# A change to a kernel

A Trainium2 kernel in raw Bass. Each change is traced through the code before it is run; then its result is given, and at the end why.

## The inputs

From the reference program:

~~~python
D_MODEL = 1024
BATCH = 1
SEQ = 256
DEPTH = 2
N_MIXERS = 2
N_Q_HEADS = 8
N_KV_HEADS = 2
HEAD_DIM = D_MODEL // N_Q_HEADS
Q_PER_KV = N_Q_HEADS // N_KV_HEADS
ROT_DIM = HEAD_DIM // 4
ROPE_THETA = 500000.0
WINDOW = 128
BLOCK = 128
D_RNN = 3 * D_MODEL // 2
N_RNN_BLOCKS = 16
RNN_BLOCK_W = D_RNN // N_RNN_BLOCKS
CONV_W = 4
CONV_LEFT = 2
LRU_C = 8.0
D_FF = 4 * D_MODEL
DN_ALPHA = (2.0 * DEPTH) ** 0.25
DN_BETA = (8.0 * DEPTH) ** -0.25
LN_EPS = 1e-5
ADA_INIT = 0.5
N_ATTN_LAYERS = (DEPTH + N_MIXERS - 1) // N_MIXERS
N_RNN_LAYERS = DEPTH // N_MIXERS
DEPTH_2 = 1
GRID_W = 64
CTX_LEN = 256
D_HY = D_MODEL // 4
D_HG = D_MODEL // 2
D_FN = D_MODEL // 4
D_MIX = D_HY + D_HG + D_FN
HY_ORDER = 2
HY_SHORT_CONV = 3
HY_BANDS = 16
HY_EMB_DIM = 1 + 2 * HY_BANDS
HY_FILTER_HIDDEN = 64
HY_DECAY_TARGET = 1e-2
HY_FAST_DECAY_PCT = 0.3
HY_SLOW_DECAY_PCT = 1.5
D_HY_PROJ = (HY_ORDER + 1) * D_HY
HG_HEAD_DIM = 128
HG_HEADS = D_HG // HG_HEAD_DIM
HG_CHUNK = 64
FN_GROUPS = 4
def setup_inputs(seed=0):
    out = dict(first_inputs(seed))
    for name, value in second_inputs(seed + 1).items():
        if name != "x":
            out[name + "_2"] = value
    return out
def setup_inputs(seed=0):
    import zlib
    import numpy as np
    out = dict(_drawn_inputs(seed))
    spreads = {}
    factors = {'attn_sinks': 8.0,
     'rnn_conv_b': 3.234,
     'rnn_b_a': 31.35,
     'rnn_b_x': 27.615,
     'ctx_2': 25.58,
     'c_ctx_2': 8.0,
     'hy_conv_b_2': 4.297,
     'hy_filt_b1_2': 2.976,
     'hy_filt_b2_2': 2.761,
     'hy_bias_2': 2.977,
     'hg_norm_g_2': 2.816,
     'fn_b_2': 8.0,
     'fn_norm_g_2': 2.697,
     'hy_filt_freq_2': 2.799,
     'hy_norm_g_2': 4.267}
    for name, (base, spread) in spreads.items():
        noise = np.random.default_rng([zlib.crc32(name.encode()), seed]).standard_normal(out[name].shape)
        drawn = base * np.exp(spread * noise) if base else spread * noise
        out[name] = __import__('jax').numpy.asarray(drawn.astype(out[name].dtype))
    for name, factor in factors.items():
        out[name] = (out[name] * factor).astype(out[name].dtype)
    return out
~~~

## The kernel

This version passes the check below. Parts that the changes do not touch are left out, as marked.

~~~python
import collections
import math
import numpy as np
import concourse.bass as bass
from concourse import mybir
F32 = mybir.dt.float32
F32R = mybir.dt.float32r
U32 = mybir.dt.uint32
I32 = mybir.dt.int32
ALU = mybir.AluOpType
ACT = mybir.ActivationFunctionType
AX = mybir.AxisListType.X
D, S, P = 1024, 256, 128
# ... lines 14 to 16 left out
NE = 16
# ... lines 18 to 22 left out
RING = 6
# ... lines 24 to 28 left out
def _cols(spec):
    at, out = 0, {}
    for name, n in spec:
        out[name] = (at, at + n)
        at += n
    return out, at
# ... lines 35 to 41 left out
T2COL, T2N = _cols([("dc", 512), ("ds", 512), ("ic", 512), ("is", 512), ("flc", 512), ("fls", 512),
                    ("fcc", 128), ("fcs", 128), ("lmask", 1024), ("iota", 16), ("zf", 256), ("decf", 512), ("decb", 512)])
W_QKV, W_ATT, W_MLP0, W_RNN, W_MLP1, W_IN2, W_OUT2, W_MOE, W_END = 0, 12, 20, 84, 132, 196, 224, 232, 424
# ... lines 45 to 48 left out
RNN_AT = {key: W_RNN + n for n, key in enumerate(RNN_SEQ)}
A2_TURNS = ((0,), (1, 12), (2,), (3, 13), (4, 14), (5, 15), (6, 7), ())
A2_ORDER = [8, 9, 10, 11] + [c for turn in A2_TURNS for c in turn] + list(range(16, 24))
ADA_COL = [2 * j for j in range(48)] + [96 + 2 * j for j in A2_ORDER]
POOL_PIECES = (1, 6, 11)
MOD_FIRST, MOD_LN0, MOD_LN1, MOD_LN2, MOD_CTX, MOD_POS, MOD_MOE = range(7)
MOE_SEQ = [(0, "g", n) for n in range(4)] + [(0, "u", n) for n in range(4)]
# ... lines 56 to 61 stand in the diff
    mlp = "ww" + "wawaww" * 8
    pieces = lambda chunks: "".join(2 * c for c in chunks)
    order = pieces("a" * 8 + "w" * 6 + "a" * 8 + "wa" * 4 + mlp)
    for b in range(NB):
        order += "aa" + "ww" * (b < 14) + "w" * (b >= 3)
    mlp = "ww" + "".join("w" + "a" * (len(turn) > 0) + "w" + "a" * (len(turn) > 1) + "ww" for turn in A2_TURNS)
# ... lines 68 to 70 left out
    for piece in range(2 * N_CHUNKS):
        kind = "p" if piece in POOL_PIECES else order[piece]
        out.append((kind, n[kind]))
        n[kind] += 1
    assert n["w"] == W_END
    return out
STREAM = stream_order()
# ... lines 78 to 96 stand in the diff
    act dve pool
    lam_abs lam_exp silu_c silu_c2 silu_cc ones
    t2 x_high x_low x_add x_next
    qk_out rope_mm rope_ps qk v_out score_mm sc smax exp prob pt_mm pt pv_mm ot
    mean_mm xc sq var_mm root
    relu relu2 h_high h_low
    xp gt xcv gate_mm gate_ps gates ti_read tl scan gelu y_gated
    f_sig sin_mm sin_arg sin filt_mm hs kf_mm kf v_val kc kct_mm kct st_mm st
    q_sig q_out zp g_sig g_out fz conv_done
# ... lines 106 to 112 stand in the diff
        self.nc = nc
        self.total = 53208
        self.base = (nc.sbuf_base + 31) // 32 * 32
        self.at = 0
        view, rounded, place = self.view, self.rounded, self.place
        PS = self.PS = nc.alloc_psum_tensor("ps", [P, 8, 512], F32)
        kt = lambda ap, n=KT: ap.rearrange("p (k t) -> p k t", k=n)
        self.kt = kt
        self.ring = view("ring", place(RING * HALF), RING * HALF)
        self.WH = rounded("w_high", place(SLOTS * HALF), SLOTS * HALF)
        self.WL = rounded("w_low", place(SLOTS * HALF), SLOTS * HALF)
        self.X = kt(view("x", place(2048), 2048))
        aT1, aT2, aC = place(2048), place(2048), place(2048)
        self.T1, self.T2 = kt(view("t_one", aT1, 2048)), kt(view("t_two", aT2, 2048))
        self.CB = view("cond", aC, 2048).rearrange("p (a n) -> p a n", a=2)
        self.MOD = view("mod", place(160), 160)
        self.PAR = view("par", place(PN), PN)
        self.RPAR = view("rpar", place(RN), RN, BW)
        self.ident = view("ident", place(P), P)
        self.ONES = view("ones", place(P), P)
        aM = place(384)
        self.MISC = view("misc", aM, 384)
        self.RS = view("rs", place(512), 512)
        aKF = place(2048)
        self.KF = view("kf", aKF, 2048)
        place(P)
        aX, aXL = place(4096), place(4096)
        self.XH = rounded("x_high", aX, 4096).rearrange("p (s k t) -> p s k t", s=2, k=KT)
        self.XL = rounded("x_low", aXL, 4096).rearrange("p (s k t) -> p s k t", s=2, k=KT)
        aB = self.at
# ... lines 143 to 151 left out
        self.ada_halves = [view("ada_half", aT1 + 1024 * j, 1024) for j in range(2)]
# ... lines 153 to 160 left out
        self.H1 = tuple(rounded("h1_" + n, aB + m * 1024, 1024).rearrange("p (a n) -> p a n", a=2) for m, n in enumerate(("high", "low")))
# ... lines 162 to 171 left out
        self.GT, self.Y = pbt("gt", aB, 4096, NB), pbt("y", aT1, 4096, NB)
# ... lines 173 to 188 left out
        self.HS = view("hs", aT1, 1024).rearrange("p (o b c) -> p o b c", o=2, b=2)
        self.HD = view("hd", aT1 + 1024, 1024).rearrange("p (o b c) -> p o b c", o=2, b=2)
# ... lines 191 to 208 left out
        self.QKP = ((self.QP, self.KP), (view("qp", aT1 + 512, 1024), view("kp", aTab2 + T2COL["decf"][0], 1024)))
# ... lines 210 to 214 left out
        self.ONEHOT = view("onehot", aB + 7168, 2 * CAP).rearrange("p (b s) -> p b s", b=2)
        self.SCAT = view("scat", aB + 8448, 1280).rearrange("p (i t) -> p i t", i=5)
        self.ROUT = view("rout", aB + 9728, 1024)
        self.MTAB = view("moe_tab", aB + 10752, MN)
        self.SGe, self.HE = (view(n, aX + 5120 + m * 1024, 1024).rearrange("p (a n) -> p a n", a=2) for m, n in enumerate(("sge", "he")))
# ... lines 220 to 225 stand in the diff
        return a
    def view(self, name, a, n, p=P):
        assert a + n <= self.total
        lo = a // 8 * 8
        return self.nc.alloc_sbuf_tensor_at(f"{name}_{lo}_{n}", [p, a + n - lo], F32, offset=self.base + 4 * lo)[:, a - lo:]
# ... lines 231 to 244 left out
    def piece(self, c):
# ... lines 246 to 252 left out
class Order:
    def __init__(self, engine, own):
        self.engine, self.own, self.sem, self.counts = engine, own, None, {}
    def __call__(self, op, *a, inc=None, **k):
        if self.sem is not None:
            self.engine.wait_ge(self.sem, self.counts[self.sem])
        self.sem = inc or self.own
        self.counts[self.sem] = self.counts.get(self.sem, 0) + 1
        return op(*a, **k).then_inc(self.sem, 1)
def load_program(nc, m, s, arrived, stream, moe, outT):
    sp = nc.sync
    groups = {}
    for c in range(2 * N_CHUNKS):
        if c >= RING:
            kind, n = STREAM[c - RING]
            if kind == "w" and WHOLE[n]:
                sp.wait_ge(s.used, n + 1)
            elif kind == "w":
                sp.wait_ge(s.w_low, split_upto(n + 1))
            elif kind == "a":
                sp.wait_ge(s.ada, n + 1)
            else:
                sp.wait_ge(s.ada_pool, n + 1)
        if c < N_STATIC:
            sp.dma_start(m.piece(c), stream[c]).then_inc(arrived[c % RING], 16)
            continue
# ... lines 279 to 289 stand in the diff
        sp.dma_start(outT[:, 4 * half:4 * half + 4, :], m.X[:, 4 * half:4 * half + 4, :]).then_inc(s.out, 16)
    sp.wait_ge(s.out, 32)
def tensor_program(nc, m, s, arrived):
    pe, PS = nc.tensor, m.PS
    def mm(out, stationary, moving, start, stop):
        return pe.matmul(out, stationary, moving, start=start, stop=stop, skip_group_check=True)
    def mm3(out, left, right, start, stop):
        mm(out, left[0], right[0], start, False)
        mm(out, left[0], right[1], False, False)
        return mm(out, left[1], right[0], False, stop)
    def weight(w, lo, n=P, p=P):
        return m.high(w, lo, n, p), m.low(w, lo, n, p)
    def pair(hl, *ix):
        return hl[0][ix], hl[1][ix]
    def out_tile(w, out, src, x_low=None, order=range(KT)):
        pe.wait_ge(s.w_low, split_upto(w + 1))
        for k in order:
            if x_low is not None and k % 2 == 0:
                pe.wait_ge(s.x_low, x_low + k // 2)
            ins = mm3(out, weight(w, k * P), pair(src, slice(None), k), k == order[0], k == order[-1])
        ins.then_inc(s.used, 1)
    def whole(w):
        c = W_AT[w]
        pe.wait_ge(arrived[c % RING], 16 * (c // RING + 1))
        return m.piece(c)
    def second_product(w, src_half, first, p=P):
        pe.wait_ge(s.w_low, split_upto(w + 1))
        for k in range(KT):
            ins = mm3(PS[:, 4 + k // 2, (k % 2) * 256:(k % 2 + 1) * 256], weight(w, k * P, P, p), src_half, first and k % 2 == 0, False)
        ins.then_inc(s.used, 1)
    XIN = (m.XH[:, 0], m.XL[:, 0])
    pe.wait_ge(s.ones, 1)
    for n2 in range(5):
        bank = n2 % 2
        if n2 >= 2:
            pe.wait_ge(s.qk_out, n2 - 1)
        for j in range(2):
            out_tile(W_QKV + 2 * n2 + j, PS[:, bank, j * 256:(j + 1) * 256], XIN, x_splits(MOD_FIRST) + 1 if n2 == 0 and j == 0 else None)
# ... lines 328 to 332 left out
        mm(PS[0:32, 2 + bank, :], m.tab("roper", 32), m.QK[0:32, 2 * n2:2 * n2 + 2, :], True, True).then_inc(s.rope_mm, 1)
    pe.wait_ge(s.qk_out, 5)
    for half in range(2):
        w = W_QKV + 10 + half
        pe.wait_ge(s.w_low, split_upto(w + 1))
        for b in range(2):
            for k in range(4):
                kk = 4 * half + k
                ins = mm3(PS[:, b, 0:256], pair(XIN, slice(None), kk, slice(b * P, (b + 1) * P)), weight(w, k * 256, 256), kk == 0, kk == KT - 1)
        ins.then_inc(s.used, 1)
# ... lines 343 to 373 left out
    def project(w0, src, order=range(KT), there=None):
        for n2 in range(4):
            for j in range(2):
                w = w0 + 2 * n2 + j
                out = PS[:, 4 + n2, j * 256:(j + 1) * 256]
                if there is None or w > w0:
                    out_tile(w, out, src, None, order)
                    continue
                pe.wait_ge(s.w_low, split_upto(w + 1))
                for k in order:
                    pe.wait_ge(s.mix_low, there[k])
                    ins = mm3(out, weight(w, k * P), pair(src, slice(None), k), k == order[0], k == order[-1])
                ins.then_inc(s.used, 1)
    pe.wait_ge(s.ot, 4)
    for n in range(KT):
        piece = whole(W_ATT + n)
        for k in range(KT):
            ins = mm(PS[:, 4 + n // 2, (n % 2) * 256:(n % 2 + 1) * 256], piece[:, k * P:(k + 1) * P], m.OT[:, k, :], k == 0, k == KT - 1)
        ins.then_inc(s.used, 1)
    def layer_norm(r):
        for k in range(KT):
            pe.wait_ge(s.x_add, 8 * r + k + 1)
# ... lines 396 to 408 left out
    def mlp(w0, t0, turns, x_low):
        for i in range(turns):
# ... lines 411 to 416 left out
            for a in range(2):
                pe.wait_ge(s.h_low, 2 * t + a + 1)
                for j in range(2):
                    second_product(w0 + 8 * i + 4 + 2 * a + j, pair(m.H1, slice(None), a, slice(j * 256, (j + 1) * 256)), t % 8 == 0 and a == 0 and j == 0)
# ... lines 421 to 423 left out
    def z_of(b):
        bank = b % 2
        if b >= 2:
            pe.wait_ge(s.gt, b - 1)
        for j in range(2):
            piece = whole(RNN_AT["z", b, j])
# ... lines 430 to 433 left out
            ins.then_inc(s.used, 1)
# ... lines 435 to 445 left out
    def out_of(b):
        piece = whole(RNN_AT["o", b, 0])
# ... lines 448 to 450 left out
        ins.then_inc(s.used, 1)
# ... lines 452 to 490 left out
    for t in range(8):
        bank = t % 4
# ... lines 493 to 500 left out
        ins.then_inc(s.used, 1)
# ... lines 502 to 504 left out
    for half in range(4):
# ... lines 506 to 512 left out
        ins.then_inc(s.used, 1)
# ... lines 514 to 529 left out
        ins = pe.transpose(PS[:, 4 + n // 4, (n % 4) * P:(n % 4 + 1) * P], m.KC[:, n // 2, (n % 2) * P:(n % 2 + 1) * P], m.ident)
# ... lines 531 to 544 left out
    def levels():
# ... lines 546 to 577 left out
        for half in range(2):
            ins = mm(PS[:, 6 + half, :], m.ONES, m.QP[:, half * 512:(half + 1) * 512], True, True)
        ins.then_inc(s.sum_mm, 1)
        yield
    def hyena_and_fourier():
        for o in range(2):
# ... lines 584 to 596 left out
            for r, tb in enumerate(("dc", "ds")):
# ... lines 598 to 604 left out
            for n in range(2):
                for r, tb in enumerate(("ic", "is")):
# ... lines 607 to 615 left out
        for b in range(2):
            for n in range(2):
                for r, tb in enumerate(("fcc", "fcs")):
# ... lines 619 to 623 left out
        for n in range(2):
            for r, tb in enumerate(("flc", "fls")):
# ... lines 626 to 648 left out
    for b in range(2):
        for k in range(KT):
            ins = mm(PS[:, 4 + b, 0:NE], m.T2[:, k, b * P:(b + 1) * P], m.par("rw", k * NE, NE), k == 0, k == KT - 1)
# ... lines 652 to 673 left out
        ins = mm(PS[:, 2, b * P:(b + 1) * P], m.ONES, m.DIAG[:, b, :], True, True)
# ... lines 675 to 680 left out
    def other_tokens():
        for k in range(KT):
            pe.wait_ge(s.xg_low, 4 if k < 4 else k + 1)
            for b in range(2):
                ins = mm(PS[:, 4 + k % 4, 0:CAP - 256], m.XT[:, b, k * P:(k + 1) * P], m.ONEHOT[:, b, 256:CAP], b == 0, b == 1)
            ins.then_inc(s.xg_mm, 1)
    def hidden(p, kind, n):
        w = MOE_AT[p, kind, n]
        pe.wait_ge(s.w_low, split_upto(w + 1))
        for a, tile in enumerate(tiles_of(p)):
# ... lines 691 to 706 stand in the diff
            pe.wait_ge(s.cw, 1)
        for n in range(4):
            hidden(p, "u", n)
    def turn(p):
        for a in range(len(tiles_of(p))):
            pe.wait_ge(s.h, tiles_upto(p - 1) + a + 1)
            for k in range(4):
# ... lines 714 to 749 stand in the diff
    for r in range(4):
        scatter(3, r)
    square_sums(SQ_END, m.MEAN, m.T2, KT)
def scalar_program(nc, m, s, arrived, cvec, par, rpar, xT, tab, ident_d, gw, ctxT, posT, tab2, fpar, moe_tab):
    act, PS = nc.scalar, m.PS
    op = Order(act, s.act)
    split = [0]
    def A(out, in_, func, inc=None, **k):
        op(act.activation, out, in_, func, inc=inc, **k)
    def high_upto(w):
        while split[0] < split_upto(min(w, W_END)):
            n = SPLIT[split[0]]
            c = W_AT[n]
            act.wait_ge(arrived[c % RING], 16 * (c // RING + 1))
            if split[0] >= SLOTS:
                act.wait_ge(s.used, SPLIT[split[0] - SLOTS] + 1)
            A(m.high(n), m.piece(c), ACT.Copy, s.w_high)
            split[0] += 1
# ... lines 768 to 774 left out
    A(m.CB[:, 0, :], m.CB[:, 0, :], ACT.Silu, s.silu_c)
# ... lines 776 to 778 left out
    for n, piece in enumerate(POOL_PIECES):
        half = m.ada_halves[n % 2]
        act.wait_ge(s.ada_pool, n + 1)
        A(half, half, ACT.Copy, s.ada_half, accum_out=m.MOD[:, piece:piece + 1])
    act.wait_ge(s.in_par, 16)
    def modulated(n, s_=0):
        for p in range(4):
            act.wait_ge(s.t2, 4 * n + p + 1)
            A(m.XH[:, s_, 2 * p:2 * p + 2, :], m.T2[:, 2 * p:2 * p + 2, :], ACT.Copy, s.x_high)
# ... lines 788 to 794 left out
        A(dst, src, ACT.Sqrt, s.root, scale=scale, bias=m.par(eps))
    modulated(MOD_FIRST)
    high_upto(4)
    for n2 in range(5):
        high_upto(min(W_QKV + 2 * n2 + 5, W_ATT))
        act.wait_ge(s.used, W_QKV + 2 * n2 + 2)
        A(m.QK[:, 2 * n2:2 * n2 + 2, :], PS[:, n2 % 2, :].rearrange("p (n t) -> p n t", n=2), ACT.Copy, s.qk_out)
    high_upto(W_ATT)
    act.wait_ge(s.in_c2, 16)
    A(m.CB[:, 1, :], m.CB[:, 1, :], ACT.Silu, s.silu_c2)
    act.wait_ge(s.used, W_ATT)
    A(m.VT, PS[:, 0:2, 0:256], ACT.Copy, s.v_out)
# ... lines 807 to 814 left out
    def attend(n):
        g, b = batches[n]
        act.wait_ge(s.pt_mm, n + 1)
        A(m.PT[:, n % 2, :, :, :], PS[:, 6:8, :].rearrange("p b (h k q) -> p (b h) k q", h=2, k=2), ACT.Copy, s.pt)
        act.wait_ge(s.pv_mm, n + 1)
        A(m.OT[:, 4 * g:4 * g + 4, b * P:(b + 1) * P], PS[:, n, :].rearrange("p (h q) -> p h q", h=4), ACT.Copy, s.ot)
# ... lines 821 to 825 left out
    high_upto(W_MLP0 + 4)
    def mlp(w0, t0, turns):
        for i in range(turns):
            t, w = t0 + i, w0 + 8 * i
            high_upto(w + 5)
            for a in range(2):
                act.wait_ge(s.used, w + 2 * a + 2)
# ... lines 833 to 836 left out
                A(m.H1[0][:, a, :], m.R2[:, a, :], ACT.Copy, s.h_high)
                high_upto(w + 7)
            high_upto(w + 12)
# ... lines 840 to 846 left out
    def z_of(b):
        bank = b % 2
        act.wait_ge(s.used, RNN_AT["z", b, 1] + 1)
# ... lines 850 to 853 left out
        A(m.XP[:, bank, 2:258], PS[0:BW, bank, 0:256], ACT.Copy)
        A(m.GT[:, b, :], PS[0:BW, bank, 256:512], ACT.Copy, s.gt)
    def gates_of(b):
        g, j, par = (b // 2) % 2, b % 2, b % 2
        act.wait_ge(s.gate_mm, b + 1)
        for d in range(2):
# ... lines 860 to 867 left out
            A(m.AA[:, g, j, d, :], m.TA[:, par, d, :], ACT.Exp, s.gates if d else None, scale=m.cs2[:, cc:cc + 1], bias=m.cs2[:, cc:cc + 1])
    def scan_pair(gi):
        g, pair = gi % 2, slice(2 * gi, 2 * gi + 2)
        A(m.TL[:, g, :, :, :], m.TL[:, g, :, :, :], ACT.Sqrt, s.tl, scale=0.25)
        A(m.GT[:, pair, :], m.GT[:, pair, :], ACT.Gelu_apprx_tanh, s.gelu)
# ... lines 873 to 883 left out
    high_upto(W_MLP1 + 4)
    act.wait_ge(s.in_cc, 16)
    A(m.CB[:, 0, :], m.CB[:, 0, :], ACT.Silu, s.silu_cc)
# ... lines 887 to 892 left out
    def rms_rows(src, n, sq, norm, eps_count, ready, sums=None):
        for k in range(0, n, 2):
            if ready is not None:
                act.wait_ge(ready[0], ready[1] + k * ready[2] // 2)
            A(sq[:, k:k + 2, :], src[:, k:k + 2, :], ACT.Square, s.sq)
        root(eps_count, m.RSTD, m.VAR if sums is None else sums, 1.0 / norm, "eps6")
# ... lines 899 to 912 left out
    def filters(step):
# ... lines 914 to 917 left out
        elif step >= 6:
            o = step - 6
            for r in range(2):
                act.wait_ge(s.kf_mm, 2 * o + r + 1)
                A(m.KFv[:, o, r, :, :], PS[:, 4 + 2 * o + r, :].rearrange("p (f c) -> p f c", f=2), ACT.Copy, s.kf)
    filters_after = {1: (0,), 2: (1,), 3: (2,), 4: (3,), 5: (4, 5), 6: (6, 7)}
    for t in range(8):
        high_upto(W_IN2 + t + 4)
        act.wait_ge(s.used, W_IN2 + t + 1)
        A(m.Fg[:, t, :], PS[:, t % 4, :], ACT.Sigmoid, s.f_sig)
        for step in filters_after.get(t, ()):
            filters(step)
    high_upto(W_IN2 + 15)
    act.wait_ge(s.used, W_IN2 + 12)
    for b in range(4):
        A(m.Vv[:, b, :], PS[:, 4 + b, :], ACT.Copy, s.v_val)
    w = W_IN2 + 12
    for n in range(2):
        high_upto(w + 2 * n + 5)
        act.wait_ge(s.used, w + 2 * n + 2)
        A(m.SG[:, n, :], PS[:, n, :], ACT.Sigmoid, s.q_sig)
    for n in range(3):
        high_upto(w + 4 + 2 * n + 5)
        act.wait_ge(s.used, w + 4 + 2 * n + 2)
        A(m.ZP[:, 2 * n:2 * n + 2, 1:257], PS[:, 2 + n % 2, :].rearrange("p (n t) -> p n t", n=2), ACT.Copy, s.zp)
    act.wait_ge(s.kct_mm, 1)
    for b in range(4):
        A(m.KCT[:, 4 * b:4 * b + 4, :], PS[:, 4 + b, :].rearrange("p (n d) -> p n d", n=4), ACT.Copy, s.kct)
    act.wait_ge(s.st_mm, 1)
    A(m.ST[:, :, :], PS[:, 4:6, :].rearrange("p b (n v) -> p (b n) v", n=4), ACT.Copy, s.st)
    for n in range(2):
        high_upto(w + 10 + 2 * n + 5)
        act.wait_ge(s.used, w + 10 + 2 * n + 2)
        act.wait_ge(s.q_out, 2)
        A(m.SG[:, n, :], PS[:, n, :], ACT.Sigmoid, s.g_sig)
    high_upto(W_OUT2 + 4)
    act.wait_ge(s.used, W_OUT2)
    A(m.FZ[:, :, :], PS[:, 3, :].rearrange("p (n t) -> p n t", n=2), ACT.Copy, s.fz)
    h4 = lambda ap: ap.rearrange("p (h t) -> p h t", h=4)
    A(h4(m.PF), m.Fg[:, 0:4, 0:S], ACT.Copy, s.pf_set)
    act.wait_ge(s.sb_set, 1)
    A(h4(m.SBk), m.Fg[:, 4:8, 0:S], ACT.Copy, s.pf_set)
    def levels():
# ... lines 961 to 973 left out
        for h in range(4):
            act.wait_ge(s.out_copy, 2 + h)
            A(m.MXS[0][:, 2 + h:3 + h, :], m.T1[:, 2 + h:3 + h, :], ACT.Copy, s.mix_high)
    def hyena_and_fourier():
        for o in range(2):
# ... lines 979 to 981 left out
            A(m.VT2[:, :, :], PS[:, 0, :].rearrange("p (b c) -> p b c", b=2), ACT.Copy, s.vt2)
# ... lines 983 to 991 left out
        for r in range(2):
            A(m.FA[:, r, :], PS[:, r, :], ACT.Copy, s.fa)
# ... lines 994 to 996 left out
        A(m.FY[:, :, :], PS[:, 2, :].rearrange("p (n t) -> p n t", n=2), ACT.Copy, s.fy)
# ... lines 998 to 1008 left out
    A(m.MXS[0][:, 0:2, :], m.T1[:, 0:2, :], ACT.Copy, s.mix_high)
    A(m.MXS[0][:, 6:8, :], m.T1[:, 6:8, :], ACT.Copy, s.mix_high)
    high_upto(W_MOE)
    rms_rows(m.X, KT, m.T2, D, 9, (s.x_add, 34, 2))
# ... lines 1013 to 1015 left out
    for b in range(2):
        A(PR[:, b, :], PS[:, 4 + b, 0:NE], ACT.Exp, s.rexp, bias=st[:, b:b + 1], accum_out=st[:, 2 + b:3 + b])
    for b in range(2):
        act.wait_ge(s.xt_mm, b + 1)
        A(m.XT[:, b, :], PS[:, 2 * b:2 * b + 2, :].rearrange("p c n -> p (c n)"), ACT.Copy, s.xt)
    for r in range(4):
        act.wait_ge(s.xg_mm, r + 1)
        A(m.XGH[:, 2 * r:2 * r + 2, 0:256], PS[:, 4 + r, :].rearrange("p (k s) -> p k s", k=2), ACT.Copy, s.xg_high)
        high_upto(W_MOE + r + 1)
# ... lines 1025 to 1041 stand in the diff
    for k in range(KT):
# ... lines 1043 to 1059 stand in the diff
    op = Order(pool, s.pool)
    op(pool.memset, m.ONES, 1.0, inc=s.ones)
    pool.wait_ge(s.silu_c, 1)
    for n, c in enumerate(POOL_PIECES):
        pool.wait_ge(arrived[c % RING], 16 * (c // RING + 1))
        if n >= 2:
            pool.wait_ge(s.ada_half, n - 1)
        op(pool.tensor_tensor, m.ada_halves[n % 2], m.piece(c), m.CB[:, 0, :], ALU.mult, inc=s.ada_pool)
# ... lines 1068 to 1078 left out
    pool.wait_ge(s.used, W_OUT2)
# ... lines 1080 to 1082 left out
    op(pool.memset, m.PBk, 1.0, inc=s.pb_set)
# ... lines 1084 to 1093 left out
        op(pool.tensor_tensor, right(kp), right(m.KBx), right(m.PBk), ALU.mult, inc=s.kp)
def vector_program(nc, m, s, arrived):
    vv, PS = nc.vector, m.PS
    op = Order(vv, s.dve)
    low, ada = [0], [0]
    def low_upto(w):
        while low[0] < split_upto(min(w, W_END)):
            n = SPLIT[low[0]]
            vv.wait_ge(s.w_high, low[0] + 1)
            op(vv.tensor_tensor, m.low(n), m.piece(W_AT[n]), m.high(n).bitcast(F32), ALU.subtract, inc=s.w_low)
            low[0] += 1
    def modulation(junk, conds=((0, 0),), only=range(2), last=True):
        for j in only:
            c = ADA_AT[2 * ada[0] + j]
            vv.wait_ge(arrived[c % RING], 16 * (c // RING + 1))
            for n, (v, off) in enumerate(conds):
                col = ADA_COL[ada[0]] + off + j
                op(vv.tensor_tensor_reduce, junk, m.piece(c), m.CB[:, v, :], 1.0, 0.0, ALU.mult, ALU.add, m.MOD[:, col:col + 1],
# ... lines 1112 to 1114 left out
    def bias(a, n, name, j):
        op(vv.tensor_tensor, m.MOD[:, a:a + n], m.MOD[:, a:a + n], m.par(name, j, n), ALU.add)
# ... lines 1117 to 1122 left out
    def low_part(n, p, s_):
        vv.wait_ge(s.x_high, x_splits(n) + p + 1)
        k = slice(2 * p, 2 * p + 2)
        op(vv.tensor_tensor, m.XL[:, s_, k, :], m.T2[:, k, :], m.XH[:, s_, k, :].bitcast(F32), ALU.subtract, inc=s.x_low)
    def add_branch(n, y, g):
        op(vv.scalar_tensor_tensor, m.X[:, n, :], y, g, m.X[:, n, :], ALU.mult, ALU.add, inc=s.x_add)
    def project(w0, gcols):
        for n2 in range(4):
            low_upto(min(w0 + 2 * n2 + 5, W_MOE))
            vv.wait_ge(s.used, w0 + 2 * n2 + 2)
            for j in range(2):
                n = 2 * n2 + j
                add_branch(n, PS[:, 4 + n2, j * 256:(j + 1) * 256], gcols[:, n:n + 1])
    def evacuate(w_end, gcols):
        vv.wait_ge(s.used, w_end)
        for n in range(KT):
            add_branch(n, PS[:, 4 + n // 2, (n % 2) * 256:(n % 2 + 1) * 256], gcols[:, n:n + 1])
# ... lines 1140 to 1142 left out
    def layer_norm(r, n_root, scale, shift, nxt_alpha):
# ... lines 1144 to 1147 left out
        for k in range(0, KT, 2):
            op(vv.tensor_tensor, m.T1[:, k:k + 2, :], m.X[:, k:k + 2, :], mean.unsqueeze(1).broadcast_to([P, 2, S]), ALU.subtract, inc=s.xc)
# ... lines 1150 to 1152 left out
        if scale is not None:
            op(vv.tensor_scalar, combo[:, 40:48], m.MOD[:, scale:scale + 8], 1.0, None, ALU.add)
            op(vv.tensor_tensor, gm, lg, combo[:, 40:48], ALU.mult)
            op(vv.tensor_tensor, bm, lb, combo[:, 40:48], ALU.mult)
            op(vv.tensor_tensor, bm, bm, m.MOD[:, shift:shift + 8], ALU.add)
# ... lines 1158 to 1160 left out
        if scale is not None:
# ... lines 1162 to 1167 left out
    def modulate_norm(n, xnorm, gname, shift, scale, s_=0):
        sc2 = m.combo[:, 0:8]
        op(vv.tensor_scalar, sc2, m.MOD[:, scale:scale + 8], 1.0, None, ALU.add)
        op(vv.tensor_tensor, sc2, sc2, m.par(gname, 0, 8), ALU.mult)
        return modulated(n, xnorm, sc2, m.MOD[:, shift:shift + 8], s_)
# ... lines 1173 to 1176 left out
    op(vv.tensor_tensor, t1, t0, lam, ALU.min, inc=s.lam_abs)
# ... lines 1178 to 1195 left out
        modulation(m.junk, only=[n for n in range(2) if 2 * j + n not in POOL_PIECES])
# ... lines 1197 to 1212 left out
        op(vv.tensor_tensor, qk, qk, rt, ALU.add, inc=s.qk)
# ... lines 1214 to 1245 left out
    for n2 in range(4):
        modulation(m.junk)
        vv.wait_ge(s.used, W_ATT + 2 * n2 + 2)
# ... lines 1249 to 1252 left out
    def conditions():
        col = ADA_COL[ada[0]]
# ... lines 1255 to 1299 left out
    def gates_of(b):
        g, j = (b // 2) % 2, b % 2
        AA, W2 = m.AA[:, g, j, :, :], m.W2[:, g, j, :, :]
        vv.wait_ge(s.gates, b + 1)
        op(vv.scalar_tensor_tensor, W2, m.TI[:, j, :, :], 1.0, m.XCV[:, b % 4, :].unsqueeze(1).broadcast_to([BW, 2, S]), ALU.add, ALU.mult, inc=s.ti_read)
        op(vv.scalar_tensor_tensor, W2, AA, 1.0, W2, ALU.add, ALU.mult)
    def scan_pair(gi):
# ... lines 1307 to 1312 left out
        pair = slice(2 * gi, 2 * gi + 2)
# ... lines 1314 to 1400 left out
    def context(step):
        if step == 0:
            vv.wait_ge(s.used, W_IN2 + 12)
# ... lines 1404 to 1436 left out
    vv.wait_ge(s.used, W_OUT2)
# ... lines 1438 to 1455 left out
    def levels():
# ... lines 1457 to 1482 left out
        op(vv.tensor_tensor, m.KP, m.Q, m.SBk, ALU.mult, inc=s.out_q)
# ... lines 1484 to 1489 left out
        for h in range(4):
            hs = slice(h * S, (h + 1) * S)
# ... lines 1492 to 1494 left out
            to_output(h + 1, slice(2 + h, 3 + h))
    def hyena_and_fourier():
        for o in range(2):
# ... lines 1498 to 1506 left out
            op(vv.tensor_tensor, m.YSp[:, 0, :], m.M1, m.M2, ALU.subtract)
# ... lines 1508 to 1535 left out
    to_output(5, slice(0, 2))
    to_output(6, slice(6, 8))
    bias(128, 16, "ada_b2", 32)
    project(W_OUT2, m.MOD[:, 112:120])
    rms_rows(9, m.X[:, :, :], m.T1[:, :, :])
    modulate_norm(MOD_MOE, m.T1, "n2g", 120, 128)
    ROUT = m.ROUT
# ... lines 1543 to 1547 left out
    def first_max(val, n, onehot, top, tmp, inc=None):
# ... lines 1549 to 1553 left out
        op(vv.tensor_tensor, onehot, tmp, top.unsqueeze(2).broadcast_to([P, 2, n]), ALU.is_equal, inc=inc)
    vv.wait_ge(s.rlogit, 1)
    op(vv.tensor_reduce, st[:, 0:2], PS[:, 4:6, 0:NE], AX, ALU.max)
# ... lines 1557 to 1559 left out
    op(vv.tensor_tensor, PR, PR, st[:, 4:6].unsqueeze(2).broadcast_to([P, 2, NE]), ALU.mult)
    op(vv.tensor_tensor, SE, PR, m.par("rb", 0, 16).unsqueeze(1).broadcast_to([P, 2, NE]), ALU.add)
    g4 = ROUT[:, 64:96].rearrange("p (g e) -> p g e", e=4)
    pairs = [(g4[:, :, 0:4:2], g4[:, :, 1:4:2]), (g4[:, :, 0:2], g4[:, :, 2:4]), (g4[:, :, 0:2], g4[:, :, 3:1:-1])]
    for j, (one, two) in enumerate(pairs):
# ... lines 1565 to 1581 left out
    op(vv.scalar_tensor_tensor, key, PS[:, 6, 0:4], 4.0, iota4, ALU.mult, ALU.subtract)
# ... lines 1583 to 1588 left out
    place = ROUT[:, 832:840].rearrange("p (b g) -> p b g", b=2)
    op(vv.scalar_tensor_tensor, base, rank, 1.0, rank, ALU.min, ALU.add)
    op(vv.scalar_tensor_tensor, place, base.unsqueeze(1).broadcast_to([P, 2, 4]), float(P), PS[:, 6, 4:12].rearrange("p (b g) -> p b g", b=2), ALU.mult, ALU.add)
    op(vv.tensor_tensor, place, place, GO, ALU.mult)
    op(vv.tensor_reduce, dest, place, AX, ALU.add)
# ... lines 1594 to 1597 left out
    first_max(ML, NE, EX, st[:, 34:36], TM)
    op(vv.scalar_tensor_tensor, ML, EX, -3e30, ML, ALU.mult, ALU.add)
    first_max(ML, NE, E2, st[:, 36:38], TM)
# ... lines 1601 to 1604 left out
    op(vv.tensor_tensor, EX, EX, st[:, 40:42].unsqueeze(2).broadcast_to([P, 2, NE]), ALU.mult)
    for b in range(2):
        op(vv.tensor_reduce, ROUT[:, 848 + 4 * b:852 + 4 * b], EX[:, b, :].rearrange("p (g j) -> p j g", g=4), AX, ALU.add, inc=s.comb_w if b else None)
    for r in range(4):
        vv.wait_ge(s.xg_high, r + 1)
        op(vv.tensor_tensor, m.XGL[:, 2 * r:2 * r + 2, 0:256], PS[:, 4 + r, :].rearrange("p (k s) -> p k s", k=2), m.XGH[:, 2 * r:2 * r + 2, 0:256].bitcast(F32), ALU.subtract, inc=s.xg_low)
        low_upto(W_MOE + r + 1)
    vv.wait_ge(s.db_mm, 1)
    for i in range(5):
        op(vv.tensor_scalar, m.SCAT[:, i, :], PS[:, 2, 0:256], m.mtab("mine")[:, i:i + 1], None, ALU.is_equal, inc=s.scat)
# ... lines 1615 to 1660 stand in the diff
    for k in range(KT):
        op(vv.tensor_scalar, m.X[:, k, :], m.T1[:, k, :], m.par("fing", k), None, ALU.mult, inc=s.final)
def build(nc, stream, xT, ctxT, posT, cvec, par, rpar, fpar, ident_d, tab, tab2, moe_tab, gw, moe, outT):
    m = Mem(nc)
    s = Sems(*[nc.alloc_semaphore(n) for n in Sems._fields])
# ... lines 1666 to 1671 left out
def tables():
# ... lines 1673 to 1698 left out
    blk = lambda m: m.reshape(2, P, S).transpose(1, 0, 2).reshape(P, 512)
    out["dc"], out["ds"] = blk(np.cos(th)), blk(np.sin(th))
    out["ic"], out["is"] = blk(np.cos(th).T / 256.0), blk(np.sin(th).T / 256.0)
    fl = 2 * np.pi * (np.outer(t, t) % S) / S
    out["flc"], out["fls"] = blk(np.cos(fl) / 16.0), blk(np.sin(fl) / 16.0)
# ... lines 1704 to 1709 left out
    out["decf"] = blk(dec)
    decb = dec.copy()
    decb[0] = 0.0
    out["decb"] = blk(decb)
# ... lines 1714 to 1732 left out
def kernel(**inputs):
    import concourse.bacc as bacc
    from concourse.bass_utils import run_bass_kernel_spmd as run
    I = {k: np.asarray(v) for k, v in inputs.items()}
# ... lines 1737 to 1764 left out
    rnn = np.stack([rnn_in[b, j] if kind == "z" else rnn_out[b] for kind, b, j in RNN_SEQ])
# ... lines 1766 to 1770 left out
    for e in range(NE):
# ... lines 1772 to 1778 left out
    stream = np.stack([weights[n] if kind == "w" else next(adas) for kind, n in STREAM[:N_STATIC]])
# ... lines 1780 to 1785 left out
    par = {"ada_b": cols(I["ada_b"]), "ada_b2": cols(I["ada_b_2"]), "ln_g": cols(I["ln_g"]), "ln_b": cols(I["ln_b"]),
# ... lines 1787 to 1790 left out
           "rw": I["router_w_2"].reshape(KT, P, NE).transpose(1, 0, 2).reshape(P, KT * NE),
# ... lines 1792 to 1807 left out
~~~

## The check

Each version is built for the chip and then run in the instruction-level simulator with its race detector on. The run must end, and the outputs must be finite and agree with the reference within bounds. A version can fail by a data race, a semaphore race, a deadlock, NaN or inf, wrong values, a read of memory that it has not written, or a refusal by the build. The simulator fills memory that was never written with NaN and refuses most reads of bytes that still belong to an earlier tile.

## Change 1, to the kernel above

~~~diff
--- before.py
+++ after.py
@@ -56,6 +56,9 @@
 for _p in range(16):
     MOE_SEQ += [(q, kind, n) for q, kind in ((_p + 1, "g"), (_p, "d"), (_p + 1, "u")) if q < 16 for n in range(4)]
 MOE_AT = {key: W_MOE + n for n, key in enumerate(MOE_SEQ)}
+EXPERTS = ((0, 0), (1, 0), (1, 1), (1, 2), (0, 1), (1, 3), (2, 0), (2, 1), (0, 2), (2, 2), (2, 3), (3, 0), (0, 3), (3, 1), (3, 2), (3, 3))
+SCATTERS = {7: 1, 12: 2, 14: 0}
+SCATTER_ORDER = (1, 2, 0, 3)
 MCOL, MN = _cols([("tri", 128), ("slot", CAP), ("mine", 5)])
 SQ_LN, SQ_CTX, SQ_POS, SQ_HY, SQ_FN, SQ_MOE, SQ_END = (0, 4, 8, 16), 12, 20, 24, 25, 26, 30
 def stream_order():
@@ -78,19 +81,22 @@
 W_AT = [c for c, (kind, _) in enumerate(STREAM) if kind == "w"]
 ADA_AT = [c for c, (kind, _) in enumerate(STREAM) if kind != "w"]
 WHOLE = [W_ATT <= w < W_MLP0 or W_RNN <= w < W_MLP1 for w in range(W_END)]
+for _p in range(16):
+    WHOLE[MOE_AT[_p, "d", 3]] = EXPERTS[_p][0] > 0
 SPLIT = [w for w in range(W_END) if not WHOLE[w]]
 def x_splits(n):
     return 4 * (n - (n > MOD_LN1))
 def split_upto(w):
     return w - sum(WHOLE[:w])
 X_MOE = 40
-Y_BANK = (4, 4, 6, 4)
 def tiles_of(p):
-    return (0, 1) if p < 4 else (p // 4 + 1,)
+    return group_tiles(EXPERTS[p][0])
+def group_tiles(i):
+    return (0, 1) if i == 0 else (i + 1,)
+def singles_upto(p):
+    return sum(EXPERTS[q][0] > 0 for q in range(p + 1))
 def tiles_upto(p):
     return sum(len(tiles_of(q)) for q in range(p + 1))
-def y_at(i):
-    return 0 if i == 0 else i % 2
 Sems = collections.namedtuple("Sems", """
     x_pos in_rnn in_c in_par in_x in_att in_c2 in_cc in_gw in_late in_filt in_sel out
     w_high w_low used ada ada_pool ada_half
@@ -106,7 +112,7 @@
     pf_set sb_set pb_set kp qp level_mm level_upd picked out_q out_mm out_sq out_copy sum_mm out_rt mix_high mix_low
     hy_tr vt2 dft_mm dft inv_mm yv mixed fa_mm fa fl_mm fy fn_mm fnz
     rlogit rmax rexp go cnt order onehot diag comb_w cw_mm cw db_mm scat xt_mm xt xg_mm xg_high xg_low
-    sig silu h ht_mm e_high e_low y_out sc_mm final
+    silu h ht_mm e_high e_whole e_low y_out y_add sc_mm final
 """)
 class Mem:
     def __init__(self, nc):
@@ -220,6 +226,7 @@
         self.HB = tuple(rounded("he_" + n, a, 1024).rearrange("p (a k s) -> p a k s", a=2, k=4) for n, a in (("high", aX + 7168), ("low", aC)))
         self.DIAG = view("diag", aC + 1024, 256).rearrange("p (b t) -> p b t", b=2)
         self.YE = view("y_experts", aKF, 2048).rearrange("p (a d) -> p a d", a=2)
+        self.HW, self.YS = view("he_whole", aT1, 128), view("y_single", aT1 + 1024, 1024)
     def place(self, n):
         a = self.at
         self.at += n
@@ -279,11 +286,11 @@
         place, kind, n = MOE_SEQ[c - N_STATIC]
         if c == N_STATIC:
             sp.wait_ge(s.order, 1)
-        if place % 4 == 0 and (kind, n) == ("g", 0):
-            i = place // 4
+        i, j = EXPERTS[place]
+        if j == 0 and (kind, n) == ("g", 0):
             groups[i] = nc.values_load(m.ROUT[0:1, 824 + i:825 + i].bitcast(I32), engines=[mybir.EngineType.SP], min_val=0, max_val=NG - 1,
                                        skip_runtime_bounds_check_because="the vector engine clamps it to 0 to 3")
-        row = groups[place // 4] * 48 + (12 * (place % 4) + 4 * "gud".index(kind) + n)
+        row = groups[i] * 48 + (12 * j + 4 * "gud".index(kind) + n)
         sp.dma_start(m.piece(c), moe[row]).then_inc(arrived[c % RING], 16)
     for half in range(2):
         sp.wait_ge(s.final, 4 * half + 4)
@@ -691,16 +698,23 @@
             for k in (2 * n, 2 * n + 1):
                 if p == 0 and kind == "g" and a == 0 and k % 2 == 0:
                     pe.wait_ge(s.xg_low, n + 1)
+                if p == 1 and kind == "g":
+                    pe.wait_ge(s.xg_low, 4 + k + 1)
                 slots = slice(tile * P, (tile + 1) * P)
                 ins = mm3(PS[:, (0 if kind == "g" else 2) + a, :], (m.XGH[:, k, slots], m.XGL[:, k, slots]), weight(w, (k % 2) * 512, 512), k == 0, k == KT - 1)
         ins.then_inc(s.used, 1)
     def gate(p, first, last):
         if first == 0 and p > 0:
             pe.wait_ge(s.silu, tiles_upto(p - 1))
+            if EXPERTS[p][0] == 0:
+                if p == 4:
+                    pe.wait_ge(s.y_out, 2)
+                else:
+                    pe.wait_ge(s.y_add, p // 2 - 2)
         for n in range(first, last):
             hidden(p, "g", n)
-            if p >= 5 and p % 4 == 1:
-                scatter(p // 4 - 1, n)
+            if p in SCATTERS:
+                scatter(SCATTERS[p], n)
     def up(p):
         if p == 0:
             pe.wait_ge(s.scat, 5)
@@ -714,36 +728,57 @@
                 ins = pe.transpose(PS[:, 2 + a, k * P:(k + 1) * P], m.HE[:, a, k * P:(k + 1) * P], m.ident)
             ins.then_inc(s.ht_mm, 1)
     def down(p):
-        i, j = p // 4, p % 4
-        if j == 0 and i > 0:
-            pe.wait_ge(s.y_out, (0, 2, 2, 3)[i])
+        i, j = EXPERTS[p]
+        if j == 0 and i >= 2:
+            pe.wait_ge(s.y_out, i + 1)
         for n in range(4):
             w = MOE_AT[p, "d", n]
+            if i > 0 and n == 3:
+                piece = whole(w)
+                pe.wait_ge(s.e_whole, singles_upto(p))
+                for half in range(2):
+                    ins = mm(PS[:, 4 + half, :], m.HW, piece[:, half * 512:(half + 1) * 512], False, j == 3)
+                ins.then_inc(s.used, 1)
+                continue
             pe.wait_ge(s.w_low, split_upto(w + 1))
             for a in range(len(tiles_of(p))):
                 if n == 0:
                     pe.wait_ge(s.e_low, tiles_upto(p - 1) + a + 1)
                 for half in range(2):
-                    ins = mm3(PS[:, Y_BANK[i] + 2 * a + half, :], pair(m.HB, slice(None), a, n), weight(w, half * 512, 512), j == 0 and n == 0, j == 3 and n == 3)
+                    if i == 0:
+                        bank, start, stop = (6 + half, 1 + 2 * half)[a], n == 0, n == 3
+                    else:
+                        bank, start, stop = 4 + half, j == 0 and n == 0, False
+                    ins = mm3(PS[:, bank, :], pair(m.HB, slice(None), a, n), weight(w, half * 512, 512), start, stop)
             ins.then_inc(s.used, 1)
     def scatter(i, r):
-        tiles = tiles_of(4 * i)
-        pe.wait_ge(s.y_out, i + 2)
-        if r >= 2 or i > 0:
-            pe.wait_ge(s.x_add, X_MOE + 8 * i + 2 * (r - 2) + 2)
+        at = SCATTER_ORDER.index(i)
+        if i == 0:
+            pe.wait_ge(s.y_add, 6)
+        else:
+            pe.wait_ge(s.y_out, i + 2)
+            if i < 3:
+                pe.wait_ge(s.y_add, 2 * i)
+        if r >= 2 or at > 0:
+            pe.wait_ge(s.x_add, X_MOE + 8 * at + 2 * (r - 2) + 2)
         for d in (2 * r, 2 * r + 1):
-            for a, tile in enumerate(tiles):
-                ins = mm(PS[:, 1 + 2 * (r % 2), (d % 2) * 256:(d % 2 + 1) * 256], m.YE[:, y_at(i) + a, d * P:(d + 1) * P], m.SCAT[:, tile, :], a == 0, a == len(tiles) - 1)
+            out, blk = PS[:, 6 + r % 2, (d % 2) * 256:(d % 2 + 1) * 256], slice(d * P, (d + 1) * P)
+            if i == 0:
+                mm(out, m.YE[:, 0, blk], m.SCAT[:, 0, :], True, False)
+                ins = mm(out, m.YE[:, 1, blk], m.SCAT[:, 1, :], False, True)
+            else:
+                ins = mm(out, m.YS[:, blk], m.SCAT[:, i + 1, :], True, True)
         ins.then_inc(s.sc_mm, 1)
     gate(0, 0, 4)
     up(0)
     other_tokens()
     for p in range(NE):
         if p < NE - 1:
-            gate(p + 1, 0, 1)
+            head = 1 if EXPERTS[p + 1][0] == 0 else 2
+            gate(p + 1, 0, head)
         turn(p)
         if p < NE - 1:
-            gate(p + 1, 1, 4)
+            gate(p + 1, head, 4)
         down(p)
         if p < NE - 1:
             up(p + 1)
@@ -1025,17 +1060,28 @@
     def signs(p):
         for a in range(len(tiles_of(p))):
             act.wait_ge(s.used, MOE_AT[p, "g", 3] + 1)
-            A(m.SGe[:, a, :], PS[:, a, :], ACT.Sigmoid, s.sig)
+            if p > 0:
+                act.wait_ge(s.h, tiles_upto(p - 1))
+            A(m.SGe[:, a, :], PS[:, a, :], ACT.Silu, s.silu)
     def turned(p):
+        quarters = 4 if EXPERTS[p][0] == 0 else 3
         for a in range(len(tiles_of(p))):
             act.wait_ge(s.ht_mm, tiles_upto(p - 1) + a + 1)
-            A(m.HB[0][:, a, :, :], PS[:, 2 + a, :].rearrange("p (k s) -> p k s", k=4), ACT.Copy, s.e_high)
-    def results(i):
-        act.wait_ge(s.used, MOE_AT[4 * i + 3, "d", 3] + 1)
-        if i >= 2:
-            act.wait_ge(s.sc_mm, 4 * (i - 1))
-        for a in range(len(tiles_of(4 * i))):
-            A(m.YE[:, y_at(i) + a, :], PS[:, Y_BANK[i] + 2 * a:Y_BANK[i] + 2 * a + 2, :].rearrange("p c n -> p (c n)"), ACT.Copy, s.y_out)
+            A(m.HB[0][:, a, 0:quarters, :], PS[:, 2 + a, 0:quarters * P].rearrange("p (k s) -> p k s", k=quarters), ACT.Copy, s.e_high)
+        if quarters == 3:
+            A(m.HW, PS[:, 2, 3 * P:4 * P], ACT.Copy, s.e_whole)
+    def results(p):
+        i, j = EXPERTS[p]
+        if (i, j) == (0, 0):
+            act.wait_ge(s.used, MOE_AT[p, "d", 3] + 1)
+            A(m.YE[:, 0, :], PS[:, 6:8, :].rearrange("p c n -> p (c n)"), ACT.Copy, s.y_out)
+            for c in range(2):
+                A(m.YE[:, 1, c * 512:(c + 1) * 512], PS[:, 1 + 2 * c, :], ACT.Copy, s.y_out if c else None)
+        elif i > 0 and j == 3:
+            act.wait_ge(s.used, MOE_AT[p, "d", 3] + 1)
+            if i >= 2:
+                act.wait_ge(s.sc_mm, 4 * (i - 1))
+            A(m.YS, PS[:, 4:6, :].rearrange("p c n -> p (c n)"), ACT.Copy, s.y_out)
     high_upto(W_MOE + 8)
     signs(0)
     high_upto(W_MOE + 12)
@@ -1043,17 +1089,14 @@
         act.wait_ge(s.xg_mm, 4 + k + 1)
         A(m.XGH[:, k, 256:CAP], PS[:, 4 + k % 4, 0:CAP - 256], ACT.Copy, s.xg_high)
     for p in range(NE):
-        w = MOE_AT.get((p + 1, "g", 0), W_END)
-        high_upto(w + (5 if p < 4 else 3))
+        w = MOE_AT[p, "d", 0] - 4
+        high_upto(w + 5)
         turned(p)
         if p < NE - 1:
-            high_upto(w + (8 if p < 4 else 6))
+            high_upto(w + 8)
             signs(p + 1)
-            high_upto(w + 10)
-        if p % 4 == 3:
-            results(p // 4)
-        if p < 4:
-            high_upto(w + 12)
+        high_upto(w + 12)
+        results(p)
     rms_rows(m.X, KT, m.T2, D, 10, (s.x_add, X_MOE + 26, 2), m.MEAN)
 def pool_program(nc, m, s, arrived):
     pool = nc.gpsimd
@@ -1615,46 +1658,58 @@
     vv.wait_ge(s.cw_mm, 1)
     CW = ROUT[:, 864:884]
     op(vv.tensor_copy, CW, PS[:, 3, 0:20], inc=s.cw)
-    def gates(p):
-        for a in range(len(tiles_of(p))):
-            vv.wait_ge(s.sig, tiles_upto(p - 1) + a + 1)
-            op(vv.tensor_tensor, m.SGe[:, a, :], m.SGe[:, a, :], PS[:, a, :], ALU.mult, inc=s.silu)
     def products(p):
         vv.wait_ge(s.used, MOE_AT[p, "u", 3] + 1)
         for a, tile in enumerate(tiles_of(p)):
-            op(vv.scalar_tensor_tensor, m.HE[:, a, :], m.SGe[:, a, :], CW[:, 4 * tile + p % 4:4 * tile + p % 4 + 1], PS[:, 2 + a, :], ALU.mult, ALU.mult, inc=s.h)
+            vv.wait_ge(s.silu, tiles_upto(p - 1) + a + 1)
+            if p > 0:
+                vv.wait_ge(s.ht_mm, tiles_upto(p - 1))
+            col = 4 * tile + EXPERTS[p][1]
+            op(vv.scalar_tensor_tensor, m.HE[:, a, :], m.SGe[:, a, :], CW[:, col:col + 1], PS[:, 2 + a, :], ALU.mult, ALU.mult, inc=s.h)
     def turned(p):
+        quarters = 4 if EXPERTS[p][0] == 0 else 3
         for a in range(len(tiles_of(p))):
             vv.wait_ge(s.e_high, tiles_upto(p - 1) + a + 1)
-            op(vv.tensor_tensor, m.HB[1][:, a, :, :], PS[:, 2 + a, :].rearrange("p (k s) -> p k s", k=4), m.HB[0][:, a, :, :].bitcast(F32), ALU.subtract, inc=s.e_low)
+            op(vv.tensor_tensor, m.HB[1][:, a, 0:quarters, :], PS[:, 2 + a, 0:quarters * P].rearrange("p (k s) -> p k s", k=quarters),
+               m.HB[0][:, a, 0:quarters, :].bitcast(F32), ALU.subtract, inc=s.e_low)
+    def sums(p):
+        if EXPERTS[p][0] == 0 and EXPERTS[p][1] > 0:
+            vv.wait_ge(s.used, MOE_AT[p, "d", 3] + 1)
+            vv.wait_ge(s.y_out, 2)
+            op(vv.tensor_tensor, m.YE[:, 0, :], m.YE[:, 0, :], PS[:, 6:8, :].rearrange("p c n -> p (c n)"), ALU.add, inc=s.y_add)
+            for c in range(2):
+                half = m.YE[:, 1, c * 512:(c + 1) * 512]
+                op(vv.tensor_tensor, half, half, PS[:, 1 + 2 * c, :], ALU.add, inc=s.y_add if c else None)
     def results(i, r):
-        vv.wait_ge(s.sc_mm, 4 * i + r + 1)
+        vv.wait_ge(s.sc_mm, 4 * SCATTER_ORDER.index(i) + r + 1)
         for d in (2 * r, 2 * r + 1):
-            add_branch(d, PS[:, 1 + 2 * (r % 2), (d % 2) * 256:(d % 2 + 1) * 256], m.MOD[:, 136 + d:137 + d])
-    low_upto(W_MOE + 8)
-    gates(0)
+            add_branch(d, PS[:, 6 + r % 2, (d % 2) * 256:(d % 2 + 1) * 256], m.MOD[:, 136 + d:137 + d])
     low_upto(W_MOE + 12)
     products(0)
     for k in range(KT):
         vv.wait_ge(s.xg_high, 4 + k + 1)
         op(vv.tensor_tensor, m.XGL[:, k, 256:CAP], PS[:, 4 + k % 4, 0:CAP - 256], m.XGH[:, k, 256:CAP].bitcast(F32), ALU.subtract, inc=s.xg_low)
     for p in range(NE):
-        w = MOE_AT.get((p + 1, "g", 0), W_END)
+        w = MOE_AT[p, "d", 0] - 4
+        back = SCATTERS.get(p + 1)
         if p > 0:
-            low_upto(w + (4 if p < 4 else 1))
+            low_upto(w + 3)
             products(p)
-        low_upto(w + (5 if p < 4 else 3))
+        low_upto(w + 4)
+        if back is not None:
+            results(back, 0)
+        low_upto(w + 5)
+        if back is not None:
+            results(back, 1)
         turned(p)
-        if p < NE - 1:
-            for r in range(4):
-                low_upto(w + 3 + r)
-                if p >= 4 and p % 4 == 0:
-                    results(p // 4 - 1, r)
-            if p < 4:
-                low_upto(w + 8)
-            gates(p + 1)
-            if p < 4:
-                low_upto(w + 12)
+        low_upto(w + 6)
+        if back is not None:
+            results(back, 2)
+        low_upto(w + 7)
+        if back is not None:
+            results(back, 3)
+        low_upto(w + 12)
+        sums(p)
     for r in range(4):
         results(3, r)
     rms_rows(10, m.X[:, :, :], m.T1[:, :, :])
~~~

### Trace

1. Hunks in order.
- Tables: `EXPERTS` mixes the four groups; `SCATTERS`, `SCATTER_ORDER` are new.
- `WHOLE` becomes true for the last "d" piece of every expert with group > 0 (12 pieces). `tiles_of` goes by group; `singles_upto` is new; `Y_BANK` and `y_at` go.
- Semaphores: `sig` removed, `e_whole` and `y_add` added.
- Memory: `HW` (128 columns at aT1), `YS` (1024 columns at aT1+1024).
- Load program: row from `(i, j)`.
- Tensor program: new waits in `gate`, new banks in `down` (6, 7, 1, 3 for group 0; 4, 5 for the others), `scatter` in banks 6, 7, `head` 1 or 2.
- Scalar program: `Silu`, `turned` with 3 quarters plus an `HW` copy, `results`.
- Vector program: `gates` removed, waits added to `products`, new `sums`, `results` by order.

2. Stream positions: relative to W_MOE, d(p) is 12+12p for p<15 and 188 for p=15. Thus `w = MOE_AT[p,"d",0]-4` is g(p+1) for p<15 and u(15) for p=15. PE consumes g(p+1), d(p), u(p+1), so `s.used` counts still follow w. The load side meets group starts at places 0, 1, 6, 11, each before any other use of `groups[i]`; place 4 reuses `groups[0]`.

3. Do the unsplit pieces hang the ring? Piece w+13 waits for `s.used` of w+7 (d3). That needs only `e_whole` of p, produced in `turned(p)`, and `down(p)`, neither of which needs w+13. It closes on `sp.wait_ge(s.used, n + 1)`.

4. Conversion lookahead: SLOTS is left out. ACT reaches w+5 before `turned(p)`; its last piece is w+4, whose slot with at least 4 slots was held by w or earlier. PE uses g0 before `turn(p)` since `head` is at least 1. At w+8 the needed uses are gate pieces, issued before `down(p)`. At w+12 the latest of them are, for p<15, d pieces, which need e_low and finished low parts. The vector engine converts w..w+2 before `products(p)` and w+4 before `turned(p)`, both already raised by ACT. For p=15 the counts clip at W_END. No cycle appears with 4 or more slots.

5. Scatter against head: for p+1=12 only scatter(2,0) precedes turn(11), yet `results(2,1)` stands before the vector `turned(11)`. Is it stuck? turn(11) needs only h(11), already given by `products(11)`; gate(12,1) and scatter(2,1) then run, reaching sc_mm 6. Round 2 waits x_add X_MOE+8+2 (round 0), and round 3 waits X_MOE+12 (round 1); both come from DVE before `turned`. No deadlock there.

6. Counters: y_out is 2 after p=0, 3 after p=5, 4 after p=10, 5 after p=15. down(6) waits 3, down(11) waits 4; scatters wait 3, 4, 5 for groups 1, 2, 3. y_add is 2, 4, 6 after p=4, 8, 12; gate(8) waits 2, gate(12) waits 4, scatter 0 waits 6. `YS` rewrites wait sc_mm 4 and 8. All are raised by one engine each, earlier in its order than the dependent consumer.

7. Banks 1 and 3 hold group 0's second tile across single experts, which of banks 0 to 3 use only 0 and 2; the next group 0 gate waits y_out or y_add. Banks 6, 7: down(0) follows gate(1), which waits xg_low up to 12, so the other tokens are read out. down(8) and down(12) wait e_low, which the Order chain puts after the vector `results` of scatters 1 and 2. Banks 4, 5: start only at j==0, n==0, after y_out. Accumulation keeps the has_written bits.

8. Buffers: SGe is rewritten after `s.h` of p-1; HE after `s.ht_mm` of p-1; HB and HW after ht_mm of p, which PE reaches after down(p-1), and matmuls complete in program order. The removed `gates` carried the read of the gate bank; ACT now reads it alone, and `silu` guards PE's next gate. HW and YS lie in T1, whose last printed read precedes the MoE; XT's and XGL's addresses are left out. The final norm's write to T1 follows sc_mm 16.

9. The unsplit quarter: ACT does
`A(m.HB[0][:, a, 0:quarters, :], PS[:, 2 + a, 0:quarters * P]..., s.e_high)` and then `A(m.HW, PS[:, 2, 3 * P:4 * P], ACT.Copy, s.e_whole)`.
DVE does `vv.wait_ge(s.e_high, ...)` and subtracts from `PS[:, 2 + a, 0:quarters * P]`. At p=1 (tiles_upto(0)=2), e_high=3 releases DVE's read of bank 2, columns 0 to 383. The same increment is what the Order wrapper makes ACT await before reading bank 2, columns 384 to 511. Does any line keep them apart? `e_whole` is awaited only by PE in `down`; `e_low` is not awaited by ACT before the copy. So two engines read bank 2, all four quadrants, released by the same count.

10. Is it harmful although both are reads and the columns are disjoint? The Trainium skill's PSUM page states that ScalarE-read with VectorE-read on one bank and quadrant raises PSUM_COLLISION even at disjoint columns, with wrong data for the readers. The former code passed the whole of bank 2+a from ACT to DVE through e_high, ACT then moving to another bank. The new copy recurs for all 12 single experts. Whether the simulator's detector counts read against read is not shown.

11. Operands: HW and the piece are both F32, as OT and its weights are; 512 columns fit a bank. `sums` takes one PSUM input and one SBUF input. YE is written by ACT at p=0 before DVE adds to it after y_out 2. Each product keeps its column, 4*tile+j, and group 0 is summed over its four experts, so the arithmetic agrees.

12. Weighing: waits, slots, counts and values close. The one open place is the unordered pair on bank 2 in `turned`, released by the same increment and first met at p=1. It is a bank conflict by the hardware rule; a checker looking only for a write in the pair would let it through. The forecast is a bank conflict, with considerable doubt.

Verdict before the run: it fails with a data race (chance of passing: 47 in 100).

### Result

The version failed with a data race.

~~~text
PsumBankConflict: PSUM bank conflict (core 0): DVE READ(ps) and the earlier Activation READ(ps) both use PSUM bank 2, partitions 0-31, and nothing orders them: the earlier instruction is Activation instruction #632 and engine DVE is only synchronized with Activation instructions through #631.
Prior Instruction I-4568 : ACT Activation wait:S[e_high]>=3 out=[dt.float32@he_whole_16384_128_152_set:[[128, 128], [1, 128]]] in=[dt.float32@ps_set+1408:[[4096, 128], [1, 128]], 0, 1, 0] func=ActivationFunctionType.Copy  update:S[e_whole]++1
Current Instruction I-8225 : DVE TensorTensor wait:S[w_low]>=201 out=[dt.float32r@he_low_149_set:[[1024, 128], [1, 384]]] in=[dt.float32@ps_set+1024:[[4096, 128], [1, 384]], dt.float32@he_high_148_set:[[1024, 128], [1, 384]]] op=AluOpType.subtract  update:S[e_low]++1
~~~

## Trying a fix

Step 9 found this fault: Activation #632, the `HW` copy, and DVE's subtract, released by `s.e_high` at 3, both read bank 2 unordered. A repair must make `e_high` cover every ACT read of that bank; copying `HW` first does so without another wait.

~~~diff
--- before.py
+++ after.py
@@ -1068,7 +1068,7 @@
         for a in range(len(tiles_of(p))):
             act.wait_ge(s.ht_mm, tiles_upto(p - 1) + a + 1)
+            if quarters == 3:
+                A(m.HW, PS[:, 2, 3 * P:4 * P], ACT.Copy, s.e_whole)
             A(m.HB[0][:, a, 0:quarters, :], PS[:, 2 + a, 0:quarters * P].rearrange("p (k s) -> p k s", k=quarters), ACT.Copy, s.e_high)
-        if quarters == 3:
-            A(m.HW, PS[:, 2, 3 * P:4 * P], ACT.Copy, s.e_whole)
     def results(p):
         i, j = EXPERTS[p]
~~~

`Order` makes ACT wait for `e_whole` before the `HB` copy, so the `e_high` that releases DVE follows both reads of bank 2. Single experts have one tile, so every count stays; `HW` is still written after `ht_mm`, hence after the previous `down`. No wait on another engine is added, and the `HW` copy needs only `ht_mm`, which the `HB` copy already awaited, so no new cycle arises. The remaining risk is a later fault that the stopped run hid, in the left-out slot count or addresses; passing is likely. Chance of passing: 85 in 100.

The patched version passed the check.

The run confirms that copying `HW` ahead of `HB` clears the conflict and that no fault hidden behind it shows; the patched version was not run on a chip. It cures the fault: `e_high` now follows ACT's last read of the bank in `turned`. The `HB` copy and DVE's subtract now both come after the `HW` copy. The "must" of the try is too strict: a wait of DVE for `e_whole` before the subtract would order the pair too. The printed lines show no second place to mend.

## Why change 1 failed

The rule is the one in step 10, from the Trainium skill's PSUM page: two engines must not be on one bank and quadrant together, two reads of disjoint columns included. In the passing kernel one ACT copy took all four quarters of each bank, so no second ACT read stood behind `e_high`. On a chip, where the reads overlap, the page's measurements for this pairing are `PSUM_COLLISION` and mostly wrong data for the readers.

The trace in hindsight. The forecast of the trace was right. Step 9 decided it, with the true pair, expert and count, and step 10 supplied the rule.
Step 9, "`e_whole` is awaited only by PE in `down`", is false: the `Order` wrapper also makes ACT's own next operation await it. In the failing version that did nothing for DVE's subtract of the same expert; in the patched version that next operation is the `HB` copy, and the wait becomes the order that was missing.
Step 7, banks 4 and 5 "start only at j==0, n==0, after y_out", is false for group 1, since the wait stands under `if j == 0 and i >= 2`; there `gate(1)`'s wait for `xg_low` up to 12 guards the banks.
Step 8, T1's "last printed read precedes the MoE", is false as worded: the closing `op(vv.tensor_scalar, m.X[:, k, :], m.T1[:, k, :], ...)` reads T1 after it. By the printed call `rms_rows(10, m.X[:, :, :], m.T1[:, :, :])`, whose body is left out, the final norm rewrites T1 before that read, and the patched version's pass shows no fault from `HW` or `YS` there.
The result settles step 10's doubt: the checker counts read against read. Step 4 rested on a guessed SLOTS, and step 8 left the addresses of `XT` and `XGL` open; the patched version's pass shows no fault from either.

To carry over. When one engine's access to a PSUM bank is split in two and the first part's semaphore releases another engine on the same bank and quadrant, check that the second part is ordered against that engine, even if both only read disjoint columns.
